# A change to a kernel

A Trainium2 kernel in raw Bass. Each change is traced through the code before it is run; then its result is given, and at the end why.

## The inputs

From the reference program:

~~~python
D_MODEL = 1024
BATCH = 1
SEQ = 512
DEPTH = 1
D_CONV = 512
CONV_K = 3
N_HEADS = 8
HEAD_DIM = 64
D_ATTN = N_HEADS * HEAD_DIM
N_IDX_HEADS = 8
IDX_DIM = 64
TOPK_MAX = 256
Q_BLOCK = 128
N_BUCKETS = 32
MAX_EXACT = 16
MAX_DISTANCE = 128
D_FF = -(-8 * D_MODEL // (3 * 256)) * 256
EPS = 1e-6
PROJ_SIZES = (
    D_CONV, D_CONV, D_CONV,
    D_ATTN, HEAD_DIM, HEAD_DIM,
    N_IDX_HEADS * IDX_DIM, IDX_DIM,
    N_IDX_HEADS,
    D_MODEL, D_MODEL,
)
N_PROJ = int(sum(PROJ_SIZES))
PROJ_SPLITS = [int(v) for v in np.cumsum(PROJ_SIZES)[:-1]]
QK_NOPE_DIM = 64
QK_ROPE_DIM = 32
V_HEAD_DIM = 64
Q_LORA_RANK = 384
KV_LORA_RANK = 256
ROPE_BASE = 10000.0
QK_DIM = QK_NOPE_DIM + QK_ROPE_DIM
ATTN_WIDTH = N_HEADS * V_HEAD_DIM
CONV_CHANNELS = 512
CONV_KERNEL = 31
N_GROUPS = 4
EXPERTS_PER_GROUP = 8
TOP_K_IN_GROUP = 2
D_EXPERT = 128
SPLIT_POINTS = tuple(int(v) for v in np.cumsum([Q_LORA_RANK, KV_LORA_RANK, QK_ROPE_DIM, 2 * CONV_CHANNELS]))
def setup_inputs(seed=0):
    out = dict(first_inputs(seed))
    for name, value in second_inputs(seed + 1).items():
        if name != "x":
            out[name + "_2"] = value
    return out
def setup_inputs(seed=0):
    import zlib
    import numpy as np
    out = dict(_drawn_inputs(seed))
    spreads = {}
    factors = {'b_gate': 8.0,
     'g_ffn': 3.578,
     'ada_b_2': 3.328,
     'norm1_g_2': 8.0,
     'norm2_g_2': 5.184,
     'q_norm_g_2': 8.0,
     'kv_norm_g_2': 8.0,
     'conv_b_2': 8.0,
     'conv_ln_g_2': 8.0,
     'conv_ln_b_2': 8.0,
     'router_group_b_2': 8.0,
     'router_expert_b_2': 7.902,
     'final_norm_g_2': 2.764}
    for name, (base, spread) in spreads.items():
        noise = np.random.default_rng([zlib.crc32(name.encode()), seed]).standard_normal(out[name].shape)
        drawn = base * np.exp(spread * noise) if base else spread * noise
        out[name] = __import__('jax').numpy.asarray(drawn.astype(out[name].dtype))
    for name, factor in factors.items():
        out[name] = (out[name] * factor).astype(out[name].dtype)
    return out
~~~

## The kernel

This version passes the check below. Parts that the changes do not touch are left out, as marked.

~~~python
from contextlib import ExitStack
import numpy as np
import concourse.bass as bass
from concourse import mybir
F32 = mybir.dt.float32
F32R = mybir.dt.float32r
I32 = mybir.dt.int32
ALU = mybir.AluOpType
ACT = mybir.ActivationFunctionType
AX = mybir.AxisListType
P = 128
D = 1024
SEQ = 512
NB = SEQ // P
DC = D // P
H = 8
HD = 64
# ... lines 18 to 23 left out
Q_RANK, KV_RANK, ROPE = 384, 256, 32
QC, KC = Q_RANK // P, KV_RANK // P
QK_DIM = HD + ROPE
TAPS = 31
CC = 512 // P
G, E = 4, 8
# ... lines 30 to 35 left out
SLABS = (
    [("kv_ikw", DC, 256)] + [("iq", DC, 256)] * 2 + [("q", DC, 256)] * 2
    + [("conv_c", DC, 256)] * 2 + [("conv_x", DC, 256)] * 2 + [("conv_b", DC, 256)] * 2
    + [("gate_a", DC, 256)] * 4 + [("branch_a", CC, 512)] * 2 + [("gate_b", DC, 256)] * 4
    + [("branch_b", CC, 512)] * 2 + [("w_out", DC, 256)] * 4
# ... lines 41 to 47 stand in the diff
for _n, (_name, _, _) in enumerate(SLABS):
    FIRST.setdefault(_name, _n)
NS = len(SLABS)
ADA_SLABS = 6 * D // 256
FFN2 = FIRST["ffn_up"] + FH + DC
TILE, JOB = {}, {}
def _number(table, names):
    n = 0
    for name, count in names:
        table[name] = n
        n += count
_number(TILE, [
# ... lines 60 to 66 stand in the diff
    ("attn_2", 2 * NB * H), ("ln_mean", 1), ("ln_var", 1), ("norm_4", 1), ("router", 1),
    ("combine", 1), ("norm_out", 1)])
SPLIT = {}
# ... lines 70 to 86 left out
NORMS = {name: n for n, name in enumerate(
    ["norm_1", "norm_2", "norm_3", "norm_x", "norm_q", "norm_kv", "ln_var", "norm_4", "norm_out"])}
def squares_done(name, part):
    k = NORMS[name]
# ... lines 91 to 109 stand in the diff
_t = 0
for _n, (_name, _, _) in enumerate(SLABS):
# ... lines 112 to 118 left out
def build(nc, a, out):
    ctx = ExitStack()
    with ctx:
        def sem(name):
            return ctx.enter_context(nc.semaphore(name))
# ... lines 124 to 129 left out
        tmp = sbuf("tmp", [P, 2, SEQ])
        square = sbuf("square", [P, 2, SEQ])
        rstd = sbuf("rstd", [P, 2, SEQ])
        pos_row = sbuf("pos_row", [P, SEQ])
        gate = sbuf("gate", [P, 2, SEQ])
# ... lines 135 to 140 left out
        h_hi = sbuf("h_hi", [P, DC, SEQ], F32R)
        h_lo = sbuf("h_lo", [P, DC, SEQ], F32R)
# ... lines 143 to 194 left out
                              ("prob_t2", [P, 2, SEQ], F32)])
# ... lines 196 to 202 stand in the diff
               ("router_hi", [P, DC, G + G * E], F32R), ("router_lo", [P, DC, G + G * E], F32R),
               ("router_b", [P, G + G * E], F32), ("rt", [P, 14, NB, G * E], F32)])
        m = memory
        iq_t, score, work, bias = m["iq_t"], m["score"], m["work"], m["bias"]
        ik_t, q_t, k_t, v_t, v_rows_1 = m["ik_t"], m["q_t"], m["k_t"], m["v_t"], m["v_rows_1"]
        mask_1, y1, prob_t1, a_hi1, a_lo1 = m["mask_1"], m["y1"], m["prob_t1"], m["a_hi1"], m["a_lo1"]
        conv_in, conv_mid, strip_t = m["conv_in"], m["conv_mid"], m["strip_t"]
        ada_raw, gate_conv, f_hi, f_lo, ada_sum = m["ada_raw"], m["gate_conv"], m["f_hi"], m["f_lo"], m["ada_sum"]
        q_h, k_h, c_hi, c_lo = m["q_h"], m["k_h"], m["c_hi"], m["c_lo"]
        l_hi, l_lo, o_hi, o_lo, prob_t2 = m["l_hi"], m["l_lo"], m["o_hi"], m["o_lo"], m["prob_t2"]
        v_rows_2, u = m["v_rows_2"], m["u"]
        e_hi, e_lo, comb, comb_t = m["e_hi"], m["e_lo"], m["comb"], m["comb_t"]
        router_w, router_b, rt = m["router_w"], m["router_b"], m["rt"]
        router_hi, router_lo = m["router_hi"], m["router_lo"]
        rope_cos, rope_sin, pos_raw, turn, angle = (m["rope"][:, n, :] for n in range(5))
# ... lines 218 to 223 stand in the diff
            return col[:, COLUMNS[name] + n:COLUMNS[name] + n + width]
        ident, flip, ones = const("ident", P), const("flip", P), const("ones", P)
        cst_loaded, col_loaded, rel_loaded = sem("cst_loaded"), sem("col_loaded"), sem("rel_loaded")
        x_loaded = [sem(f"x_loaded{n}") for n in range(2)]
        x_again = [sem(f"x_again{n}") for n in range(2)]
        slab_full = [sem(f"slab_full{w}") for w in range(W)]
        hi_done, lo_done = sem("hi_done"), sem("lo_done")
        tile_done = sem("tile_done")
        bank_free = [sem(f"bank_free{b}") for b in range(8)]
# ... lines 233 to 236 left out
        normed, high = sem("normed"), sem("high")
        var_ready, rstd_ready = sem("var_ready"), sem("rstd_ready")
        split_done = sem("split_done")
        strip_sum, strip_stored, strip_turned = sem("strip_sum"), sem("strip_stored"), sem("strip_turned")
        bias_sum = sem("bias_sum")
        turned = sem("turned")
        dots_done, dots_used = sem("dots_done"), sem("dots_used")
        logits_done, probs_ready, probs_turned, pv_done = (
            sem("logits_done"), sem("probs_ready"), sem("probs_turned"), sem("pv_done"))
# ... lines 246 to 251 stand in the diff
            sem("router_loaded"), sem("router_split"), sem("routed"), sem("shift_ready"), sem("exp_ready"))
        weights_ready, weights_turned, comb_stored = (
            sem("weights_ready"), sem("weights_turned"), sem("comb_stored"))
        comb_full, comb_used = [sem(f"comb_full{w}") for w in range(2)], sem("comb_used")
        out_ready, stored = sem("out_ready"), sem("stored")
        step = sem("step")
        def width(n):
            return SLABS[n][1] * SLABS[n][2]
# ... lines 260 to 262 left out
        def runs(eng, n0, count, body, size=2):
# ... lines 264 to 272 left out
        def tile_is_done(eng, t, i=0, per=0):
            eng.wait_ge(tile_done, t + 1 + i * per)
        def tile_is_taken(eng, t, i=0, per=0):
            eng.wait_ge(bank_free[t % 4], t // 4 + 1 + i * (per // 4))
# ... lines 277 to 280 left out
                tile_is_done(eng, base_t + IN_ATTN["values", r // H])
# ... lines 282 to 285 left out
        def _(sp):
            def load_slab(n, i=0, per=0):
                if n >= W:
                    sp.wait_ge(lo_done, n - W + 1 + i * per)
                sp.dma_start(raw[:, n % W, 0:width(n)], a["wpack"][n + i * per][:, 0:width(n)]) \
                    .then_inc(slab_full[n % W], 16)
# ... lines 292 to 311 left out
            sp.wait_ge(split_done, SPLIT["conv_1"] + CC)
            sp.dma_start(strip_t[:], bass.AP(tensor=strip_dram, offset=0, ap=[[1, P], [GELEM, H], [1, SEQ]])) \
                .then_inc(strip_turned, 16)
            runs(sp, first_a, FIRST["w_out"] - first_a, load_slab)
            for half in range(2):
                for c in range(half * DC // 2, (half + 1) * DC // 2):
                    tile_is_taken(sp, TILE["branch_b"] + c)
                cs = slice(half * DC // 2, (half + 1) * DC // 2)
                sp.dma_start(x[:, cs, :], x_dram[:, cs, :]).then_inc(x_again[half], 16)
                load_slab(FIRST["w_out"] + 2 * half)
                load_slab(FIRST["w_out"] + 2 * half + 1)
            for half in range(2):
                n0, s0 = FIRST["ffn_up"] + half * (FH + DC), half * (FH + 2)
                down = n0 + FH
                def up(n, i=0, per=0, n0=n0, s0=s0):
# ... lines 327 to 349 left out
            tile_is_done(sp, TILE["conv_out"] + DC - 1)
# ... lines 351 to 365 stand in the diff
                for d in range(4):
                    load_slab(n0 + E + d, i, E + 4)
# ... lines 368 to 375 left out
        def _(pool):
            def low_part(n, i=0, per=0):
# ... lines 378 to 387 stand in the diff
        @block.scalar
        def _(act):
            def high_part(n, i=0, per=0, tiles=0):
                act.wait_ge(slab_full[n % W], 16 * (n // W + 1) + i * (per // W * 16))
                if n >= W:
                    act.wait_ge(tile_done, TILE_END[n - W] + i * tiles)
                act.copy(whi[:, n % W, 0:width(n)], raw[:, n % W, 0:width(n)]).then_inc(hi_done, 1)
            def root(name):
                k = NORMS[name]
# ... lines 397 to 404 stand in the diff
                        act.copy(hi[:, c, :], tmp[:, c % 2, :]).then_inc(high, 1)
                    else:
                        act.activation(hi[:, c, :], tmp[:, c % 2, :], ACT.Identity,
                                       bias=ada[:, shift + c:shift + c + 1]).then_inc(high, 1)
            def take(out_ap, t, func, bias=0.0, i=0, per=0):
                tile_is_done(act, t, i, per)
                act.activation(out_ap, bank[t % 4][:], func, bias=bias).then_inc(bank_free[t % 4], 1)
            def attention(base_j, base_t, prob_t, first, full, gate_slab, take_gate):
                for r in range(NB * H + 1):
                    if r < NB * H:
                        blk, h = r // H, r % H
                        w = SEQ if full else P * (blk + 1)
                        job_is_taken(act, base_j + attn_jobs(r, "logits"))
                        act.activation(square[:, r % 2, 0:w], square[:, r % 2, 0:w], ACT.Exp,
                                       bias=neg_max[:, r % 2:r % 2 + 1], scale=-1.0,
                                       accum_out=sums[:, blk, h:h + 1]).then_inc(probs_ready, 1)
                    if r >= 1:
                        s = r - 1
                        w = SEQ if full else P * (s // H + 1)
                        act.wait_ge(probs_turned, first + s + 1)
# ... lines 425 to 427 left out
                        act.copy(prob_t[:, s % 2, 0:w], bank[4 + j % 4][:, 0:w]).then_inc(bank_free[4 + j % 4], 1)
# ... lines 429 to 432 left out
            def after(n, i=0, per=0, tiles=0):
                name, k = SLABS[n][0], n - FIRST[SLABS[n][0]]
                if name == "iq" and k == 1:
                    for d in range((NB - 1) * H):
# ... lines 437 to 440 left out
                        act.activation(gate[:, d % 2, 0:w], bank[4 + j % 4][:, 0:w], ACT.Relu) \
                            .then_inc(bank_free[4 + j % 4], 1)
                elif name == "gate_a":
                    for c in (2 * k, 2 * k + 1):
                        take(y1[:, c, :], TILE["gate_a"] + c, ACT.Sigmoid, column("b_gate", c))
# ... lines 446 to 451 stand in the diff
                    act.activation(c_act[:], column("c", 0, DC), ACT.Silu).then_inc(c_ready, 1)
# ... lines 453 to 462 left out
                elif n == FFN2 + FH + DC - 1:
                    act.wait_ge(angles_ready, 1)
                    act.activation(rope_sin, angle, ACT.Sin).then_inc(rope_ready, 1)
                    act.activation(rope_cos, turn, ACT.Sin).then_inc(rope_ready, 1)
# ... lines 467 to 481 stand in the diff
                        tile_is_done(act, t)
                        act.copy(k_h[0:HD, 2 * q, :], bank[t % 4][0:HD, :])
                        act.copy(k_h[0:HD, 2 * q + 1, :], bank[t % 4][HD:P, :]).then_inc(bank_free[t % 4], 1)
                    for blk in range(NB * k):
                        take(v_rows_2[:, blk, :], TILE["w_ukv"] + 4 + blk, ACT.Copy)
                elif name == "gate_conv" and k == 0:
                    act.wait_ge(heads_ready, 3)
                    attention(JOB["attn_2"], TILE["attn_2"], prob_t2, NB * H, True, n,
                              lambda c, t: take(gate_conv[:, c, :], t, ACT.Sigmoid))
# ... lines 491 to 516 stand in the diff
                    tile_is_taken(act, t - 3 if e >= 2 else t - 3 - 8, i, tiles)
# ... lines 518 to 520 left out
            act.wait_ge(col_loaded, 16)
            root("norm_1")
            highs(DC, h_hi)
            up, moe = FIRST["ffn_up"], FIRST["moe_up"]
# ... lines 525 to 539 left out
            for n in range(FIRST["latents"], moe):
# ... lines 541 to 553 stand in the diff
        @block.tensor
        def _(pe):
            def tile_bank(t, i=0, per=0):
                if t >= 4:
                    pe.wait_ge(bank_free[t % 4], t // 4 + i * (per // 4))
                return bank[t % 4]
            def job_bank(j):
                if j >= 4:
                    pe.wait_ge(bank_free[4 + j % 4], j // 4)
                return bank[4 + j % 4]
            def product(t, n, c0, rhs, i=0, per=0, tiles=0, ready=None):
                ps = tile_bank(t, i, tiles)
                hi, lo = parts(n)
                kc = SLABS[n][1]
                for k in range(kc):
                    if ready is not None:
                        pe.wait_ge(split_done, ready + k + 1 + i * per)
                    x_hi, x_lo = rhs(k)
                    wh, wl = hi[:, k, c0:c0 + P], lo[:, k, c0:c0 + P]
                    pe.matmul(ps[:], wh, x_hi, start=(k == 0), stop=False)
                    pe.matmul(ps[:], wl, x_hi, start=False, stop=False)
                    mm = pe.matmul(ps[:], wh, x_lo, start=False, stop=(k == kc - 1))
                mm.then_inc(tile_done, 1)
# ... lines 577 to 592 left out
            def chunks(hi, lo):
                return lambda k: (hi[:, k, :], lo[:, k, :])
# ... lines 595 to 617 left out
                    ps = tile_bank(base_t + IN_ATTN["gate", c])
# ... lines 619 to 628 left out
            def attention(base_j, base_t, prob_t, first, full, gate_slab, q, k, v):
# ... lines 630 to 651 left out
                def turn_rows(blk):
                    t = base_t + IN_ATTN["turned", blk]
                    tile_is_taken(pe, base_t + IN_ATTN["values", blk])
                    b = tile_bank(t)
                    for c in range(CC):
                        mm = pe.transpose(b[:, c * P:(c + 1) * P], tmp[:, blk % 2, c * P:(c + 1) * P], ident)
                    mm.then_inc(tile_done, 1)
                logits(0)
                logits(1)
                for r in range(NB * H):
# ... lines 662 to 675 stand in the diff
            sum_squares("norm_1")
# ... lines 677 to 684 left out
            for s in range(NB):
                mm = pe.transpose(b[:, s * HD:(s + 1) * HD], v_t[HD:P, s * P:(s + 1) * P], ident[HD:P, HD:P])
# ... lines 687 to 759 left out
            for blk in range(NB):
# ... lines 761 to 763 left out
                for k in range(KC):
# ... lines 765 to 768 left out
                    mm = pe.matmul(ps[:], x_lo, hi[:, k, :], start=False, stop=(k == KC - 1))
                mm.then_inc(tile_done, 1)
            pe.wait_ge(heads_ready, 3)
            for t in (4, 5, 6, 7):
                tile_is_taken(pe, TILE["w_ukv"] + t)
            attention(JOB["attn_2"], TILE["attn_2"], prob_t2, NB * H, True, FIRST["gate_conv"],
# ... lines 775 to 798 stand in the diff
            sum_squares("norm_4")
# ... lines 800 to 821 left out
                            product(TILE["moe"] + 2 * e + q, n0 + e, q * P, h, i, 0, tiles)
# ... lines 823 to 841 left out
        def _(dve):
            class Steps:
                n, i, per = 0, 0, 0
            def link(ins):
                Steps.n += 1
                ins.then_inc(step, 1)
                dve.wait_ge(step, Steps.n + Steps.i * Steps.per)
# ... lines 849 to 859 left out
            def take(ins, t, i=0, per=0):
                ins.then_inc(bank_free[t % 4], 1)
                tile_is_taken(dve, t, i, per)
# ... lines 863 to 865 left out
            def split(src, hi, lo):
                link(dve.tensor_copy(hi, src))
                dve.tensor_tensor(lo, src, hi.bitcast(F32), ALU.subtract).then_inc(split_done, 1)
            def squares(name, c, count, src, gain=None, parts=square):
                if c == 0 and parts is square and NORMS[name]:
                    dve.wait_ge(summed, 2 * NORMS[name])
                part = parts[:, 0 if c == 0 else 1, :]
                ins = (dve.tensor_tensor(part, src, src, ALU.mult) if gain is None else
                       dve.scalar_tensor_tensor(part, src, gain, src, ALU.mult, ALU.mult))
                if c == count - 1:
                    ins.then_inc(squared, 1)
                    return
                if c:
                    link(ins)
                    ins = dve.tensor_tensor(parts[:, 0, :], parts[:, 0, :], part, ALU.add)
                if c == count - 2:
                    ins.then_inc(squared, 1)
                    dve.wait_ge(squared, squares_done(name, 0))
                else:
                    link(ins)
            def root_of(name, wait=True):
                k = NORMS[name]
                dve.reciprocal(rstd[:, k % 2, :], rstd[:, k % 2, :]).then_inc(var_ready, 1)
                if wait:
                    dve.wait_ge(rstd_ready, k + 1)
            def variance(name, count):
# ... lines 892 to 894 left out
                take_job(dve.tensor_scalar(rstd[:, k % 2, :], bank[4 + j % 4][:], 1.0 / (count * P), EPS,
# ... lines 896 to 902 stand in the diff
                    ins = (dve.tensor_tensor(lo[:, c, :], t, t_hi, ALU.subtract) if shift is None else
                           dve.scalar_tensor_tensor(lo[:, c, :], t, ada[:, shift + c:shift + c + 1], t_hi,
                                                    ALU.add, ALU.subtract))
                    ins.then_inc(split_done, 1)
                for c in range(count):
# ... lines 908 to 918 stand in the diff
                tile_is_done(dve, t, i, per)
                return bank[t % 4]
            def attention_logits(r, base_j, first, full):
# ... lines 922 to 925 left out
                dve.wait_ge(logits_done, first + r + 1)
# ... lines 927 to 1006 left out
                    link(dve.scalar_tensor_tensor(sc[:, w - P:w], const("after", P), FILL, sc[:, w - P:w],
                                                  ALU.mult, ALU.add))
            link(dve.tensor_scalar(mask_1[:, 0:P], const("after", P), NEG, None, ALU.mult))
# ... lines 1010 to 1021 left out
            def advance(work_left, n):
                for _ in range(n):
                    next(work_left, None)
# ... lines 1025 to 1054 left out
            for hh in range(H):
                j = JOB["bias"] + hh
# ... lines 1057 to 1068 stand in the diff
                    dve.wait_ge(x_again[c // (DC // 2)], 16)
                take(dve.tensor_tensor(x[:, c, :], x[:, c, :], tile(t)[:], ALU.add), t)
# ... lines 1071 to 1075 left out
            def modulation(s, i=0, per=0, slot=0):
                dve.wait_ge(ada_full[slot], 16 * (s // 2 + 1) + i * (per // 2 * 16))
# ... lines 1078 to 1162 left out
            def rotate(t, rows):
                take(dve.tensor_copy(turn[0:rows, :], tile(t)[0:rows, :]), t)
                link(dve.stream_shuffle(angle[0:rows, :], turn[0:rows, :],
                                        [(r + ROPE // 2) % ROPE for r in range(ROPE)]))
                link(dve.tensor_tensor(turn[0:rows, :], turn[0:rows, :], rope_cos[0:rows, :], ALU.mult))
                link(dve.tensor_tensor(angle[0:rows, :], angle[0:rows, :], rope_sin[0:rows, :], ALU.mult))
# ... lines 1169 to 1176 left out
            for c in range(CC):
                t = TILE["glu_a"] + c
# ... lines 1179 to 1186 stand in the diff
                            link(dve.tensor_scalar(dst, src, w_tap, column("conv_b", c), ALU.mult, ALU.add))
                        elif tap < TAPS - 1:
                            link(dve.scalar_tensor_tensor(dst, src, w_tap, dst, ALU.mult, ALU.add))
                        else:
                            dve.scalar_tensor_tensor(dst, src, w_tap, dst, ALU.mult, ALU.add).then_inc(conv_done, 1)
# ... lines 1192 to 1246 stand in the diff
                                              ALU.mult, ALU.add), t)
                squares("norm_4", c, DC, x[:, c, :])
            dve.wait_ge(router_loaded, 32)
            link(dve.tensor_copy(router_hi[:], router_w[:]))
# ... lines 1251 to 1256 stand in the diff
                return t.to_broadcast([P, NB, n])
            def first_best(values, best, n, key, out_ap):
                link(dve.tensor_tensor(key, values, wide(best, n), ALU.is_equal))
# ... lines 1260 to 1265 stand in the diff
            b = bank[4 + j % 4][:, 0:NB * 36].rearrange("p (b e) -> p b e", b=NB)
# ... lines 1267 to 1271 left out
            dve.tensor_tensor(small(0, G), logits_g, wide(best, G), ALU.subtract).then_inc(shift_ready, 1)
# ... lines 1273 to 1286 left out
            dve.wait_ge(exp_ready, 2)
# ... lines 1288 to 1292 left out
            link(dve.reciprocal(scale_w, scale_w))
# ... lines 1294 to 1326 stand in the diff
def bucket_of(distance):
# ... lines 1328 to 1346 left out
    w_uq, w_ukv = v["w_uq_2"][0], v["w_ukv_2"][0]
# ... lines 1348 to 1350 left out
    def put(n, blocks):
        kc, c = SLABS[n][1:]
        dst = pack[n, :, :kc * c].reshape(P, kc, c)
        c0 = 0
        for b in blocks:
            dst[:, :, c0:c0 + b.shape[1]] = b.reshape(kc, P, b.shape[1]).transpose(1, 0, 2)
            c0 += b.shape[1] if b.shape[1] % HD == 0 else P - c0 % P
    count = {}
# ... lines 1359 to 1363 left out
        elif name in ("iq", "q", "conv_c", "conv_x", "conv_b", "gate_a", "gate_b"):
            first = at_in[{"conv_b": 0, "conv_c": 1, "conv_x": 2, "q": 3, "iq": 6, "gate_a": 9, "gate_b": 10}[name]]
            put(n, [w_in[:, first + k * c:first + (k + 1) * c]])
        elif name in ("branch_a", "branch_b", "w_out"):
# ... lines 1368 to 1376 left out
        elif name in ("glu_a", "glu_b", "gate_attn", "gate_conv"):
# ... lines 1378 to 1385 left out
        elif name in ("conv_out", "o_attn", "w_out_2"):
# ... lines 1387 to 1402 left out
    order = ["g_mix", "b_gate", "conv_w", "g_ffn", "g_final", "c_2", "ada_b_2", "norm1_g_2", "norm2_g_2",
             "q_norm_g_2", "kv_norm_g_2", "conv_w_2", "conv_b_2", "conv_ln_g_2", "conv_ln_b_2", "final_norm_g_2"]
# ... lines 1405 to 1428 left out
~~~

## The check

Each version is built for the chip and then run in the instruction-level simulator with its race detector on. The run must end, and the outputs must be finite and agree with the reference within bounds. A version can fail by a data race, a semaphore race, a deadlock, NaN or inf, wrong values, a read of memory that it has not written, or a refusal by the build. The simulator fills memory that was never written with NaN and refuses most reads of bytes that still belong to an earlier tile. The race detector takes semaphore waits and drains, with what follows from them, as order. Queue order serves between TensorE's matmuls and transposes, except in the row-tile case below; on another engine it does not order a compute instruction's write after an earlier compute instruction's read, whatever the distance. It also counts as data races, when nothing orders them, two engines on one PSUM bank and 32-partition quadrant, reads included; two matmuls from different row tiles of one tiling mode into one bank and quadrant; and two Pool instructions in which different Q7 cores both read or both write the same 16 partitions, the cores being counted from each operand's start partition. A wait on an engine's compute instruction covers its earlier compute instructions. Most reads of SBUF or PSUM bytes last written under another tensor's name are refused, padding included.

## Change 1, to the kernel above

~~~diff
--- before.py
+++ after.py
@@ -41,7 +41,7 @@
     + ([("ffn_up", DC, 256)] * FH + [("ffn_down", FH, 128)] * DC) * 2
     + [("latents", DC, 256)] * 3 + [("glu_b", DC, 256)] * 2 + [("glu_a", DC, 256)] * 2
     + [("w_uq", QC, 384)] * 2 + [("w_ukv", KC, 512)] * 2 + [("gate_conv", DC, 256)] * 4
-    + [("o_attn", CC, 256), ("gate_attn", DC, 256)] * 4 + [("conv_out", CC, 512)] * 2
+    + [("gate_attn", DC, 256), ("o_attn", CC, 256)] * 4 + [("conv_out", CC, 512)] * 2
     + [("w_out_2", DC, 256)] * 4 + ([("moe_up", DC, 256)] * E + [("moe_down", E, 256)] * 4) * G
 )
 FIRST = {}
@@ -60,7 +60,8 @@
     ("kv_ikw", 2), ("iq", 4), ("q", 4), ("conv_c", 4), ("conv_x", 4), ("conv_b", 4), ("gate_a", 8),
     ("branch_a", 8), ("attn_1", DC + 2 * NB), ("branch_b", 8), ("w_out", 8),
     ("ffn_up_0", 2 * FH), ("ffn_down_0", DC), ("ffn_up_1", 2 * FH), ("ffn_down_1", DC),
-    ("latents", 6), ("glu_b", 4), ("glu_a", 4), ("w_uq", 6), ("w_ukv", 8), ("attn_2", DC + 2 * NB), ("o_and_gate", 16), ("conv_out", 8), ("w_out_2", 8), ("moe", 24 * G)])
+    ("latents", 6), ("glu_b", 4), ("glu_a", 4), ("w_uq", 6), ("w_ukv", 8), ("attn_2", DC + 2 * NB),
+    ("gate_and_o", 16), ("conv_out", 8), ("w_out_2", 8), ("moe", 24 * G)])
 _number(JOB, [
     ("norm_1", 1), ("strip", 2), ("v_rows", 1), ("iw_rows", 1), ("dots", (NB - 1) * H), ("bias", H),
     ("attn_1", 2 * NB * H), ("norm_2", 1), ("ada", 1), ("norm_3", 1), ("norm_x", 1), ("norm_q", 1), ("norm_kv", 1),
@@ -91,19 +92,23 @@
     side_by_side = {("norm_3", 1): 1, ("norm_x", 0): -1}
     return 2 * k + part + 1 + side_by_side.get((name, part), 0)
 TILES_OF = {"kv_ikw": 2, "branch_a": 4, "branch_b": 4, "conv_out": 4, "ffn_down": 1, "w_uq": 3, "w_ukv": 4}
-PER_STEP = DC * DC // (NB * H)
+PER_STEP = [1 if r >= (NB - 1) * H and r % 2 == 0 else 2 for r in range(NB * H)]
+GATE_LEFT = DC * DC - sum(PER_STEP)
 def attention_tiles():
-    order, done_in = [], [[] for _ in range(NB * H)]
+    order, done_in, unit = [], [[] for _ in range(NB * H)], 0
     for r in range(NB * H):
-        for unit in range(r * PER_STEP, (r + 1) * PER_STEP):
-            if unit % DC == DC - 1:
-                order.append(("gate", unit // DC))
-                done_in[r].append(unit // DC)
+        for _ in range(PER_STEP[r]):
+            unit += 1
+            if unit % DC == 0:
+                order.append(("gate", unit // DC - 1))
+                done_in[r].append(unit // DC - 1)
         if r and r % H == 0:
             order.append(("values", r // H - 1))
         if r % H == 4 and r > H:
             order.append(("turned", r // H - 1))
-    order += [("values", NB - 1), ("turned", NB - 1)]
+    order += [("values", NB - 1), ("turned", NB - 1), ("gate", DC - 1)]
+    assert unit + GATE_LEFT == DC * DC and unit // DC == DC - 1
+    done_in[NB * H - 1].append(DC - 1)
     return {key: n for n, key in enumerate(order)}, done_in
 IN_ATTN, GATE_DONE = attention_tiles()
 TILE_END = []
@@ -196,7 +201,7 @@
         memory.update(made)
         base_3.enter_context(nc.sbuf_tensor("place_3b", [P, size // 4], F32))
         stage([("v_rows_2", [P, NB, H * HD], F32),
-               ("u", [P, CC + 1, SEQ + TAPS - 1], F32)])
+               ("u", [P, CC + 2, SEQ + TAPS - 1], F32)])
         base_3.close()
         stage([("e_hi", [P, E, SEQ], F32R), ("e_lo", [P, E, SEQ], F32R), ("comb", [P, 2, SEQ], F32),
                ("comb_t", [G * E, SEQ], F32), ("router_w", [P, DC, G + G * E], F32),
@@ -218,6 +223,9 @@
         bank = [ctx.enter_context(nc.psum_tensor(f"bank{b}", [P, 512], F32)) for b in range(8)]
         strip_dram = nc.dram_tensor("strip_dram", [H, GELEM], F32)
         comb_dram = nc.dram_tensor("comb_dram", [G * E, SEQ], F32)
+        conv_place = [0, 1, 2, CC + 1]
+        def convolved(c):
+            return u[:, conv_place[c], TAPS - 1:]
         def const(name, width=1):
             return cst[:, CONST[name]:CONST[name] + width]
         def column(name, n=0, width=1):
@@ -246,6 +254,7 @@
         pos_loaded, angles_ready, rope_ready = sem("pos_loaded"), sem("angles_ready"), sem("rope_ready")
         heads_ready = sem("heads_ready")
         pads_ready = sem("pads_ready")
+        pool_step, pool_conv_done = sem("pool_step"), sem("pool_conv_done")
         conv_done, mean_done, scaled, silu_done = (
             sem("conv_done"), sem("mean_done"), sem("scaled"), sem("silu_done"))
         router_loaded, router_split, routed, shift_ready, exp_ready = (
@@ -351,15 +360,16 @@
             sp.dma_start(router_w[:], a["router_w"]).then_inc(router_loaded, 16)
             sp.dma_start(router_b[:], a["router_b"].to_broadcast([P, G + G * E])).then_inc(router_loaded, 16)
             n0 = FIRST["moe_up"]
-            load_slab(n0)
-            load_slab(n0 + 1)
+            for e in range(4):
+                load_slab(n0 + e)
             job_is_taken(sp, JOB["combine"])
             sp.dma_start(comb_dram.ap(), comb_t[:]).then_inc(comb_stored, 16)
             sp.wait_ge(comb_stored, 16)
             def moe_group(i, first):
                 for e in range(E):
+                    if not (first and e < 4):
+                        load_slab(n0 + e, i, E + 4)
                     if not (first and e < 2):
-                        load_slab(n0 + e, i, E + 4)
                         sp.wait_ge(comb_used, e - 1 + i * E)
                     row = comb_dram.ap()[e:e + 1, :] if first else comb_dram.ap()[bass.ds(e + i * E, 1), :]
                     sp.dma_start(comb[:, e % 2, :], row.to_broadcast([P, SEQ])).then_inc(comb_full[e % 2], 16)
@@ -378,10 +388,37 @@
                 pool.wait_ge(hi_done, n + 1 + i * per)
                 pool.tensor_tensor(wlo[:, n % W, 0:width(n)], raw[:, n % W, 0:width(n)],
                                    whi[:, n % W, 0:width(n)].bitcast(F32), ALU.subtract).then_inc(lo_done, 1)
+            def taps():
+                c = CC - 1
+                tile_is_taken(pool, TILE["glu_a"] + c)
+                dst = convolved(c)
+                for tap in range(TAPS):
+                    src, w_tap = u[:, c + 1, tap:tap + SEQ], column("conv_w_2", tap * CC + c)
+                    if tap == 0:
+                        ins = pool.tensor_scalar(dst, src, w_tap, column("conv_b", c), ALU.mult, ALU.add)
+                    else:
+                        ins = pool.scalar_tensor_tensor(dst, src, w_tap, dst, ALU.mult, ALU.add)
+                    if tap == TAPS - 1:
+                        ins.then_inc(pool_conv_done, 1)
+                    else:
+                        ins.then_inc(pool_step, 1)
+                        pool.wait_ge(pool_step, tap + 1)
+                    yield
+            pool.wait_ge(col_loaded, 16)
+            taps_left = taps()
             n = 0
             while n < NS:
+                if SLABS[n][0] == "gate_conv":
+                    low_part(n)
+                    for _ in range(9 if n > FIRST["gate_conv"] else 4):
+                        next(taps_left)
+                    if n == FIRST["gate_conv"] + 3:
+                        assert next(taps_left, None) is None
+                    n += 1
+                    continue
                 count = 1
-                while n + count < NS and width(n + count) == width(n):
+                while width(n + count if n + count < NS else n) == width(n) and n + count < NS \
+                        and SLABS[n + count][0] != "gate_conv":
                     count += 1
                 runs(pool, n, count, low_part)
                 n += count
@@ -397,8 +434,8 @@
                 act.wait_ge(var_ready, k + 1)
                 act.activation(rstd[:, k % 2, :], rstd[:, k % 2, :], ACT.Sqrt).then_inc(rstd_ready, 1)
             made = [0]
-            def highs(count, hi, shift=None):
-                for c in range(count):
+            def highs(count, hi, shift=None, start=0):
+                for c in range(start, start + count):
                     made[0] += 1
                     act.wait_ge(normed, made[0])
                     if shift is None:
@@ -446,6 +483,10 @@
                 elif name == "gate_b" and k == 0:
                     attention(JOB["attn_1"], TILE["attn_1"], prob_t1, 0, False, n,
                               lambda c, t: take(x[:, c, :], t, ACT.Sigmoid, column("b_gate", DC + c)))
+                elif name == "branch_b":
+                    highs(CC, h_hi, start=CC * k)
+                elif name == "conv_out":
+                    highs(CC, h_hi, start=CC * k)
                 elif name == "w_out" and k == 3:
                     root("norm_2")
                     highs(DC, h_hi)
@@ -467,15 +508,22 @@
                     root("norm_3")
                     highs(DC, h_hi, shift=0)
                     root("norm_x")
-                elif name == "latents" and k == 2:
-                    root("norm_q")
-                    highs(QC, l_hi)
-                    root("norm_kv")
-                    highs(KC, l_hi[:, QC:, :])
                 elif name == "glu_b":
                     act.wait_ge(pads_ready, 1)
                     for c in (2 * k, 2 * k + 1):
                         take(u[:, c + 1, TAPS - 1:], TILE["glu_b"] + c, ACT.Sigmoid)
+                    if k == 0:
+                        root("norm_q")
+                        highs(QC, l_hi)
+                    else:
+                        root("norm_kv")
+                        highs(KC, l_hi[:, QC:, :])
+                elif name == "w_uq":
+                    for q in range(2):
+                        t, head = TILE["w_uq"] + 3 * k + q, 4 * k + 2 * q
+                        tile_is_done(act, t)
+                        act.copy(q_h[0:HD, head, :], bank[t % 4][0:HD, :])
+                        act.copy(q_h[0:HD, head + 1, :], bank[t % 4][HD:P, :]).then_inc(bank_free[t % 4], 1)
                 elif name == "w_ukv":
                     for q in range(4 - 4 * k):
                         t = TILE["w_ukv"] + q
@@ -491,26 +539,20 @@
                 elif name == "gate_attn":
                     k //= 2
                     for c in (2 * k, 2 * k + 1):
-                        t = TILE["o_and_gate"] + 4 * k + c % 2
+                        t = TILE["gate_and_o"] + 4 * k + c % 2
                         if k:
-                            tile_is_taken(act, t - 4)
-                        else:
-                            act.wait_ge(probs_ready, 2 * NB * H)
-                            tile_is_taken(act, TILE["attn_2"] + IN_ATTN["turned", NB - 1])
-                        take(gate[:, c % 2, :], t + 2, ACT.Sigmoid)
+                            tile_is_taken(act, t - 2)
+                        take(gate[:, c % 2, :], t, ACT.Sigmoid)
                     if k == 1:
                         root("ln_var")
                         for c in range(CC):
                             act.wait_ge(scaled, c + 1)
-                            act.activation(u[:, c, TAPS - 1:], u[:, c, TAPS - 1:], ACT.Silu,
+                            act.activation(convolved(c), convolved(c), ACT.Silu,
                                            bias=column("conv_ln_b", c), scale=column("conv_ln_g", c)) \
                                 .then_inc(silu_done, 1)
                 elif name == "w_out_2" and k == 3:
                     root("norm_4")
                     highs(DC, h_hi, shift=3 * DC)
-                    for v, n_v in ((0, G), (1, E)):
-                        act.wait_ge(shift_ready, v + 1)
-                        act.activation(rt[:, v, :, 0:n_v], rt[:, v, :, 0:n_v], ACT.Exp).then_inc(exp_ready, 1)
                 elif name == "moe_up":
                     e = k
                     t = TILE["moe"] + 2 * e
@@ -541,13 +583,18 @@
                 if SLABS[n][0] != "gate_conv":
                     high_part(n + W)
                 after(n)
-            def moe_group(i, per, tiles, count):
+            def moe_group(i, per, tiles, count, first=False):
                 for k in range(E + 4):
                     if k < count:
                         high_part(moe + W + k, i, per, tiles)
                     if k < E:
                         after(moe + k, i, per, tiles)
-            with act.Fori(0, G - 1) as i:
+                    if first and k == 0:
+                        for v, n_v in ((0, G), (1, E)):
+                            act.wait_ge(shift_ready, v + 1)
+                            act.activation(rt[:, v, :, 0:n_v], rt[:, v, :, 0:n_v], ACT.Exp).then_inc(exp_ready, 1)
+            moe_group(0, 0, 0, E + 4, True)
+            with act.Fori(1, G - 1) as i:
                 moe_group(i, E + 4, 24, E + 4)
             moe_group(G - 1, E + 4, 24, E + 4 - W)
             root("norm_out")
@@ -662,14 +709,18 @@
                     turn_probs(r)
                     if r + 2 < NB * H:
                         logits(r + 2)
-                    for _ in range(PER_STEP):
+                    for _ in range(PER_STEP[r]):
                         next(gate_work)
                     if r >= 1:
                         values(r - 1)
                     if r % H == 4 and r > H:
                         turn_rows(r // H - 1)
                 values(NB * H - 1)
+                for _ in range(GATE_LEFT // 2):
+                    next(gate_work)
                 turn_rows(NB - 1)
+                for _ in gate_work:
+                    pass
             def half_rows(hh):
                 return slice(HD * (hh % 2), HD * (hh % 2 + 1))
             pe.wait_ge(cst_loaded, 16)
@@ -775,24 +826,24 @@
                       lambda hh, blk: q_h[0:QK_DIM, hh, blk * P:(blk + 1) * P],
                       lambda hh, w: k_h[0:QK_DIM, hh, 0:w],
                       lambda hh, s: v_rows_2[:, s, hh * HD:(hh + 1) * HD])
-            for blk in range(NB):
-                tile_is_taken(pe, TILE["attn_2"] + IN_ATTN["turned", blk])
             for k in range(4):
-                n = FIRST["o_attn"] + 2 * k
-                t = TILE["o_and_gate"] + 4 * k
+                n = FIRST["gate_attn"] + 2 * k
+                t = TILE["gate_and_o"] + 4 * k
                 slab(n)
                 for q in range(2):
-                    product(t + q, n, q * P, chunks(o_hi, o_lo))
+                    product(t + q, n, q * P, h)
+                if k == 0:
+                    b = job_bank(JOB["ln_mean"])
+                    pe.wait_ge(conv_done, CC - 1)
+                    pe.wait_ge(pool_conv_done, 1)
+                    for c in range(CC):
+                        mm = pe.matmul(b[:], ones, convolved(c), start=(c == 0), stop=(c == CC - 1))
+                    mm.then_inc(mean_done, 1)
+                    tile_is_taken(pe, TILE["attn_2"] + IN_ATTN["turned", NB - 1])
                 slab(n + 1)
                 for q in range(2):
-                    product(t + 2 + q, n + 1, q * P, h)
+                    product(t + 2 + q, n + 1, q * P, chunks(o_hi, o_lo))
                 if k == 0:
-                    b = job_bank(JOB["ln_mean"])
-                    for c in range(CC):
-                        pe.wait_ge(conv_done, c + 1)
-                        mm = pe.matmul(b[:], ones, u[:, c, TAPS - 1:], start=(c == 0), stop=(c == CC - 1))
-                    mm.then_inc(mean_done, 1)
-                if k == 1:
                     sum_squares("ln_var")
             dense("conv_out", "conv_out", chunks(c_hi, c_lo), ready=SPLIT["conv_2"])
             dense("w_out_2", "w_out_2", h, ready=SPLIT["merged_2"])
@@ -896,7 +947,7 @@
                                            ALU.mult, ALU.add), j)
                 root_of(name)
             made = [0]
-            def normalized(name, first, count, src, gain, hi, lo, shift=None):
+            def two_parts(first, count, put, hi, lo, shift=None):
                 def low(c):
                     dve.wait_ge(high, made[0] + c + 1)
                     t, t_hi = tmp[:, c % 2, :], hi[:, c, :].bitcast(F32)
@@ -908,11 +959,13 @@
                     if c >= 2:
                         low(c - 2)
                         dve.wait_ge(split_done, first + c - 1)
-                    normalize(name, src(c), gain(c), tmp[:, c % 2, :]).then_inc(normed, 1)
+                    put(c, tmp[:, c % 2, :]).then_inc(normed, 1)
                 low(count - 2)
                 low(count - 1)
                 dve.wait_ge(split_done, first + count)
                 made[0] += count
+            def normalized(name, first, count, src, gain, hi, lo, shift=None):
+                two_parts(first, count, lambda c, slot: normalize(name, src(c), gain(c), slot), hi, lo, shift)
             def normalize(name, src, gain, out_ap):
                 return dve.scalar_tensor_tensor(out_ap, src, gain, rstd[:, NORMS[name] % 2, :], ALU.mult, ALU.mult)
             def tile(t, i=0, per=0):
@@ -1057,12 +1110,12 @@
                 dve.wait_ge(bias_sum, hh + 1)
                 take_job(dve.tensor_copy(bias[:, hh, :], bank[4 + j % 4][:]), j)
             attention(JOB["attn_1"], TILE["attn_1"], 0, False, a_hi1, a_lo1)
-            for c in range(DC):
+            def merged_1(c, slot):
                 t = TILE["branch_b"] + c
                 tile_is_taken(dve, TILE["attn_1"] + IN_ATTN["gate", c])
-                take(dve.tensor_tensor(tmp[:, c % 2, :], x[:, c, :], tile(t)[:], ALU.mult), t)
-                link(dve.tensor_tensor(tmp[:, c % 2, :], tmp[:, c % 2, :], y1[:, c, :], ALU.add))
-                split(tmp[:, c % 2, :], h_hi[:, c, :], h_lo[:, c, :])
+                take(dve.tensor_tensor(slot, x[:, c, :], tile(t)[:], ALU.mult), t)
+                return dve.tensor_tensor(slot, slot, y1[:, c, :], ALU.add)
+            two_parts(SPLIT["merged_1"], DC, merged_1, h_hi, h_lo)
             for c in range(DC):
                 t = TILE["w_out"] + c
                 if c % (DC // 2) == 0:
@@ -1179,8 +1232,8 @@
                 tile_is_taken(dve, TILE["glu_b"] + c)
                 take(dve.tensor_tensor(u[:, c + 1, TAPS - 1:], u[:, c + 1, TAPS - 1:], tile(t)[:], ALU.mult), t)
             def convolution():
-                for c in range(CC):
-                    dst = u[:, c, TAPS - 1:]
+                for c in range(CC - 1):
+                    dst = convolved(c)
                     for tap in range(TAPS):
                         src, w_tap = u[:, c + 1, tap:tap + SEQ], column("conv_w_2", tap * CC + c)
                         if tap == 0:
@@ -1192,55 +1245,47 @@
                             dve.wait_ge(conv_done, c + 1)
                         yield
             taps = convolution()
-            def two_heads(dst, h0, t):
-                b = tile(t)
-                dve.tensor_copy(dst[0:HD, h0, :], b[0:HD, :])
-                take(dve.tensor_copy(dst[0:HD, h0 + 1, :], b[HD:P, :]), t)
             for half in range(2):
-                t = TILE["w_uq"] + 3 * half
-                for q in range(2):
-                    two_heads(q_h, 4 * half + 2 * q, t + q)
-                rotate(t + 2, P)
+                rotate(TILE["w_uq"] + 3 * half + 2, P)
                 for q in range(4):
                     ins = dve.tensor_tensor(q_h[HD:QK_DIM, 4 * half + q, :], turn[32 * q:32 * (q + 1), :],
                                             angle[32 * q:32 * (q + 1), :], ALU.add)
                 ins.then_inc(heads_ready, 1)
                 dve.wait_ge(heads_ready, 2 + half)
-            advance(taps, 60)
             def mask(blk):
                 link(dve.tensor_scalar(gate[:, blk % 2, :], pos_row[:], pos_col[:, blk:blk + 1], NEG, ALU.is_gt, ALU.mult))
             attention(JOB["attn_2"], TILE["attn_2"], NB * H, True, o_hi, o_lo, before=mask,
-                      between=lambda: advance(taps, 2))
-            advance(taps, 200)
+                      between=lambda: advance(taps, 3))
+            advance(taps, TAPS * CC)
             def gated(k):
                 for c in (2 * k, 2 * k + 1):
-                    t = TILE["o_and_gate"] + 4 * k + c % 2
-                    tile_is_taken(dve, t + 2)
+                    t = TILE["gate_and_o"] + 4 * k + 2 + c % 2
+                    tile_is_taken(dve, t - 2)
                     take(dve.tensor_tensor(q_h[:, c, :], gate[:, c % 2, :], tile(t)[:], ALU.mult), t)
-            gated(0)
             mean = prob_t2[:, 0, :]
             j = JOB["ln_mean"]
             dve.wait_ge(mean_done, 1)
             take_job(dve.tensor_scalar(mean, bank[4 + j % 4][:], 1.0 / (CC * P), None, ALU.mult), j)
             for c in range(CC):
-                link(dve.tensor_tensor(u[:, c, TAPS - 1:], u[:, c, TAPS - 1:], mean, ALU.subtract))
-                squares("ln_var", c, CC, u[:, c, TAPS - 1:])
-            gated(1)
+                link(dve.tensor_tensor(convolved(c), convolved(c), mean, ALU.subtract))
+                squares("ln_var", c, CC, convolved(c))
+            gated(0)
             variance("ln_var", CC)
             for c in range(CC):
-                dve.tensor_tensor(u[:, c, TAPS - 1:], u[:, c, TAPS - 1:], rstd[:, NORMS["ln_var"] % 2, :],
-                                  ALU.mult).then_inc(scaled, 1)
-            gated(2)
+                dve.tensor_tensor(convolved(c), convolved(c), rstd[:, NORMS["ln_var"] % 2, :], ALU.mult) \
+                    .then_inc(scaled, 1)
+            gated(1)
             for c in range(CC):
                 dve.wait_ge(silu_done, c + 1)
-                split(u[:, c, TAPS - 1:], c_hi[:, c, :], c_lo[:, c, :])
+                split(convolved(c), c_hi[:, c, :], c_lo[:, c, :])
+            gated(2)
             gated(3)
-            for c in range(DC):
+            def merged_2(c, slot):
                 t = TILE["conv_out"] + c
                 tile_is_taken(dve, TILE["attn_2"] + IN_ATTN["gate", c])
-                take(dve.tensor_tensor(tmp[:, c % 2, :], gate_conv[:, c, :], tile(t)[:], ALU.mult), t)
-                link(dve.tensor_tensor(tmp[:, c % 2, :], tmp[:, c % 2, :], q_h[:, c, :], ALU.add))
-                split(tmp[:, c % 2, :], h_hi[:, c, :], h_lo[:, c, :])
+                take(dve.tensor_tensor(slot, gate_conv[:, c, :], tile(t)[:], ALU.mult), t)
+                return dve.tensor_tensor(slot, slot, q_h[:, c, :], ALU.add)
+            two_parts(SPLIT["merged_2"], DC, merged_2, h_hi, h_lo)
             for c in range(DC):
                 t = TILE["w_out_2"] + c
                 take(dve.scalar_tensor_tensor(x[:, c, :], tile(t)[:], ada[:, 2 * DC + c:2 * DC + c + 1], x[:, c, :],
@@ -1251,6 +1296,17 @@
             dve.tensor_tensor(router_lo[:], router_w[:], router_hi[:].bitcast(F32), ALU.subtract).then_inc(router_split, 1)
             variance("norm_4", DC)
             normalized("norm_4", SPLIT["h4"], DC, lambda c: x[:, c, :], lambda c: mod[:, 1, c:c + 1], h_hi, h_lo, shift=3 * DC)
+            def hidden(e, i=0):
+                t = TILE["moe"] + 2 * e
+                tile_is_taken(dve, t, i, 24)
+                take(dve.tensor_tensor(tmp[:, e % 2, :], gate[:, e % 2, :], tile(t + 1, i, 24)[:], ALU.mult),
+                     t + 1, i, 24)
+            def weighted(e, i=0):
+                dve.wait_ge(comb_full[e % 2], 16 * (e // 2 + 1) + i * (E // 2 * 16))
+                dve.tensor_tensor(tmp[:, e % 2, :], tmp[:, e % 2, :], comb[:, e % 2, :], ALU.mult) \
+                    .then_inc(comb_used, 1)
+                dve.wait_ge(comb_used, e + 1 + i * E)
+                split(tmp[:, e % 2, :], e_hi[:, e, :], e_lo[:, e, :])
             def small(v, n):
                 return rt[:, v, :, 0:n]
             def wide(t, n):
@@ -1260,6 +1316,7 @@
                 link(dve.tensor_tensor(key, key, const("ramp", n).unsqueeze(1).to_broadcast([P, NB, n]), ALU.mult))
                 link(dve.tensor_reduce(small(13, 1), key, AX.X, ALU.max))
                 link(dve.tensor_tensor(out_ap, key, wide(small(13, 1), n), ALU.is_equal))
+            hidden(0)
             dve.wait_ge(routed, 1)
             j = JOB["router"]
             logits_g, logits_e = small(3, G), small(4, G * E)
@@ -1294,33 +1351,31 @@
             link(dve.tensor_tensor(top, top, wide(scale_w, E), ALU.mult))
             dve.tensor_tensor(four, top.unsqueeze(2).to_broadcast([P, NB, G, E]),
                               group.unsqueeze(3).to_broadcast([P, NB, G, E]), ALU.mult).then_inc(weights_ready, 1)
+            hidden(1)
             dve.wait_ge(weights_turned, 1)
             j = JOB["combine"]
             dve.tensor_copy(comb_t[:], bank[4 + j % 4][0:G * E, :]).then_inc(bank_free[4 + j % 4], 1)
-            def moe_group(i, last):
+            def moe_group(i, first, last):
                 for e in range(E):
-                    t = TILE["moe"] + 2 * e
-                    tile_is_taken(dve, t, i, 24)
-                    take(dve.tensor_tensor(tmp[:, e % 2, :], gate[:, e % 2, :], tile(t + 1, i, 24)[:], ALU.mult),
-                         t + 1, i, 24)
-                    dve.wait_ge(comb_full[e % 2], 16 * (e // 2 + 1) + i * (E // 2 * 16))
-                    dve.tensor_tensor(tmp[:, e % 2, :], tmp[:, e % 2, :], comb[:, e % 2, :], ALU.mult) \
-                        .then_inc(comb_used, 1)
-                    dve.wait_ge(comb_used, e + 1 + i * E)
-                    split(tmp[:, e % 2, :], e_hi[:, e, :], e_lo[:, e, :])
+                    if not (first and e < 2):
+                        hidden(e, i)
+                        weighted(e, i)
                 for c in range(DC):
                     t = TILE["moe"] + 2 * E + c
                     take(dve.scalar_tensor_tensor(x[:, c, :], tile(t, i, 24)[:], ada[:, 5 * DC + c:5 * DC + c + 1],
                                                   x[:, c, :], ALU.mult, ALU.add), t, i, 24)
                     if last:
                         squares("norm_out", c, DC, x[:, c, :])
-            base = Steps.n
-            with dve.Fori(0, G - 1) as i:
-                Steps.i, Steps.per = i, E
-                moe_group(i, False)
+            weighted(0)
+            weighted(1)
+            moe_group(0, True, False)
+            base = Steps.n - E
+            with dve.Fori(1, G - 1) as i:
+                Steps.n, Steps.i, Steps.per = base, i, E
+                moe_group(i, False, False)
             assert Steps.n - base == E
             Steps.n, Steps.i, Steps.per = base + (G - 1) * E, 0, 0
-            moe_group(G - 1, True)
+            moe_group(G - 1, False, True)
             variance("norm_out", DC)
             for c in range(DC):
                 normalize("norm_out", x[:, c, :], column("final_norm_g", c), x[:, c, :]).then_inc(out_ready, 1)
~~~

### Trace

1. The hunks, in order.
 - SLABS puts `gate_attn` before `o_attn`; TILE renames `o_and_gate` to `gate_and_o`.
 - `PER_STEP` becomes a list, and gate tile 7 moves to the end of `IN_ATTN`.
 - `u` grows from CC+1 to CC+2 rows. `conv_place` and `convolved` choose the output rows. `pool_step` and `pool_conv_done` are new semaphores.
 - SP loads four MoE slabs before the combine store.
 - Pool runs the taps of convolution channel block 3 between the `gate_conv` low parts.
 - ScalarE: `highs` gains `start` and is called after `branch_b` and `conv_out`. norm_q and norm_kv move under `glu_b`, two head copies move here, gate waits are removed, and the router Exp moves into the first MoE group.
 - PE: the gate tail, the gate/o order and the place of ln_mean change.
 - VectorE: `two_parts` serves both merges, the convolution covers three blocks, `gated` is reordered, and MoE splits into `hidden` and `weighted`.

2. Attention schedule. `PER_STEP` is 1 at r = 24, 26, 28, 30 and 2 elsewhere: 28*2+4 = 60, so `GATE_LEFT` = 4 and 60//8 = 7; the asserts hold. The order is g0 g1 v0 g2 | t0 g3 v1 g4 | t1 g5 v2 t2 | g6 v3 t3 g7. Does PE issue it that way? Unit 56 ends g6 at r = 29. After `values(31)` come two units, `turn_rows(3)`, then the last two units, so v3, t3, g7 agree.

3. g7 has position 15, bank 3, and starts as the second unit of r = 29. It needs t2 (position 11, same bank) taken by VectorE. Can PE block for ever there? `logits(31)` is issued before that unit, so VectorE can reach row 31. The line that takes t2 is left out; nothing printed makes it later than that. ScalarE's loop has r = 32, where only s = 31 is valid, so an index by s takes g7 after the last prob copy. That line is also left out. No fault is shown.

4. Pool taps. `next` runs 4+9+9+9 = 31 = TAPS times and the 32nd call returns None, so the assert holds. Each of taps 0 to 29 increments `pool_step`, and Pool waits for tap+1 before the next tap rereads dst. This meets the Trainium skill's GPSIMD warning that consecutive Pool instructions are no barrier. Operands are in SBUF and the scalars are [P,1]. Source is u row 4, destination row 5. VectorE reads rows 1 to 3 and writes rows 0 to 2. Is row 4 complete? `tile_is_taken(pool, TILE["glu_a"] + c)` with c = 3 waits for its multiply, and the pad writes are VectorE or earlier work behind `pads_ready`. PE waits `conv_done` 3 and `pool_conv_done` 1 before reading all four rows. Row 5 adds 542*4 = 2168 bytes per partition; the total cannot be formed from the printed lines.

5. Gate buffer. Removed for k = 0 are the waits on `probs_ready` and t3. Could ScalarE overwrite a mask that VectorE still reads? ScalarE has already waited `job_is_taken` for logits 31 before its Exp, and that Exp consumes the masked row, so the mask reads precede it. For k > 0, t-2 is the o tile of k-1 with the same c%2, which `gated(k-1)` takes while reading that slot. This closes.

6. `two_parts` for merged_1. VectorE: at c = 0 and 1 it takes branch_b tiles 0 and 1 and increments `normed`. At c = 2 it first runs `low(0)`, which does `dve.wait_ge(high, made[0] + c + 1)`. So branch_b tiles 2 and 3 are not taken until ScalarE has run `highs` for c = 0 and 1. Formerly `split` did both parts on VectorE with no ScalarE in the chain.

7. Where does ScalarE run those highs? In `after(n)` for `branch_b`: k = 0 does c 0..3. The printed loop from latents on has `high_part(n + W)` ahead of `after(n)`, and `moe_group` has the same order. The loop for the early slabs is among the lines left out; if it has that order, `high_part(branch_b0 + W)` precedes the first highs.

8. Which slab is branch_b0 + W? SLABS has branch_b0, branch_b1, w_out0..3. The increments use `per // W` with per 12. The first MoE group runs `high_part(moe + W)` before the router Exp that the combine depends on, while SP preloads e < 4, so W is at most 3 for that to work. W = 2 gives w_out0, W = 3 gives w_out1. `high_part` begins with `act.wait_ge(slab_full[n % W], ...)`, so ScalarE waits for that slab's load.

9. When does SP load it? The unchanged half loop runs `tile_is_taken(sp, TILE["branch_b"] + c)` for c = 0..3, then the x reload, then `load_slab(FIRST["w_out"])` and the next. So w_out0 and w_out1 load only after tile 3 is taken.

10. Does the chain close on itself? SP waits for VectorE to take tiles 2 and 3. VectorE, at c = 2, waits for `high` of c = 0. ScalarE waits for w_out0 or w_out1 before reaching those highs. SP has not issued that load. No other line increments `high` for merged_1 or loads that slab. With W = 3, gate_b3 + W is w_out0, so ScalarE is stuck even before `after(branch_b0)` in whichever order that function comes. Only W = 2 with an early loop calling `after` first would escape: the highs for 0..3 would then let VectorE take tile 3.

11. Same test for `conv_out`. ScalarE's `high_part(conv_out0 + W)` waits for four conv_out tiles done, which four banks allow without VectorE advancing. VectorE takes 0 and 1 before the highs, and 2 and 3 after those of c = 0 and 1. SP's printed wait on `conv_out` precedes the router load, not w_out_2, so no such cycle appears here. Slots: `low(c-2)` and the wait on `split_done` precede each rewrite of tmp[c%2].

12. MoE. SP's loads of n0+2 and n0+3 need low parts of at most n0+1 when W = 2, which come from high parts at w_out_2. `hidden(0)` and `hidden(1)` use tmp slots 0 and 1, and `weighted` finishes both before `hidden(2)`. Steps: E links per group, base shifted by E and the Fori begun at 1, so the counts agree.

13. Ranking. Steps 6 to 10 give a cycle among SP, VectorE and ScalarE at the first merge, long before any output and independent of timing. It rests on ScalarE's early loop having the order of its printed sibling, or on W = 3. No race or illegal operand was found ahead of it. The forecast is a hang.

Verdict before the run: it deadlocks (chance of passing: 22 in 100).

### Result

The version was refused by the build.

~~~text
ValueError: I-705: Engine Pool is invalid for TensorScalarPtr instruction. Must be DVE. A scalar_tensor_tensor runs only on the Vector engine (DVE), and the compiler refuses the program. Use nc.vector.scalar_tensor_tensor
  line 1481, in kernel: build(nc, aps, out)
  line 385, in build: @block.gpsimd
  line 414, in _: next(taps_left)
  line 400, in taps: ins = pool.scalar_tensor_tensor(dst, src, w_tap, dst, ALU.mult, ALU.add)
~~~

## Trying a fix

The message refuses `pool.scalar_tensor_tensor` in `taps`: its TensorScalarPtr instruction must be on DVE. Line 400 is that call, reached through `next(taps_left)` at line 414. Tap 0 issued `pool.tensor_scalar` with its two column scalars and was not refused; tap 1 is the first to take the `else` branch. Step 4 checked memories, scalar shapes and waits, but not the engine of the opcode. The change set it off by copying VectorE's fused tap to Pool. A repair that keeps block 3 there needs a multiply, an add and a scratch row. `rstd` slot 1 serves without more space: norm_kv used it, ln_var uses slot 0, and norm_4 takes slot 1 only later. The scratch write, its read and the next tap each need a wait. No other printed Pool line has this opcode.

~~~diff
--- before.py
+++ after.py
@@ -398,10 +398,13 @@
                         ins = pool.tensor_scalar(dst, src, w_tap, column("conv_b", c), ALU.mult, ALU.add)
                     else:
-                        ins = pool.scalar_tensor_tensor(dst, src, w_tap, dst, ALU.mult, ALU.add)
+                        part = rstd[:, NORMS["norm_kv"] % 2, :]
+                        pool.tensor_scalar(part, src, w_tap, None, ALU.mult).then_inc(pool_step, 1)
+                        pool.wait_ge(pool_step, 2 * tap)
+                        ins = pool.tensor_tensor(dst, dst, part, ALU.add)
                     if tap == TAPS - 1:
                         ins.then_inc(pool_conv_done, 1)
                     else:
                         ins.then_inc(pool_step, 1)
-                        pool.wait_ge(pool_step, tap + 1)
+                        pool.wait_ge(pool_step, 2 * tap + 1)
                     yield
             pool.wait_ge(col_loaded, 16)
~~~

Both replacement opcodes already occur on Pool. The count is 1 after tap 0, 2*tap after each product and 2*tap+1 after each sum; the last sum increments `pool_conv_done`. The glu_a wait likely covers norm_kv's reads of the scratch row, and `mean_done` orders norm_4 after Pool. A left-out use of `rstd` slot 1 that nothing orders against Pool's taps would be a new race. The larger risk is the cycle of steps 6 to 10 at `branch_b`, likely if ScalarE's early loop calls `high_part` before `after`. Chance of passing: 38 in 100.

The patched version deadlocked.

~~~text
DeadlockException: Deadlock detected!
simulate(): machine quiescent with 42 timeline(s) still parked — deadlock:
  core 0 I-1212: parked on SemWait { wait: SyncWait { sync_type: semaphore, id: 108, ant_name: Some("slab_full1"), wait_mode: sem_ge_imm, wait_value: Some(192), wait_reg: None }, receive_overhead_ns: 4 }
  core 0 I-125: parked on SemWait { wait: SyncWait { sync_type: semaphore, id: 112, ant_name: Some("bank_free0"), wait_mode: sem_ge_imm, wait_value: Some(15), wait_reg: None }, receive_overhead_ns: 0 }
  core 0 I-3720: parked on DeviceAcquire { device: Engine { engine: PE, component: WAIT_STAGE }, role: OTHER, parts: DeviceParts { mask: 65535, mode: 0 } }
  core 0 I-3720: parked on SemWait { wait: SyncWait { sync_type: semaphore, id: 112, ant_name: Some("bank_free0"), wait_mode: sem_ge_imm, wait_value: Some(15), wait_reg: None }, receive_overhead_ns: 29 }
[cut]
~~~

### A second try, on top of the first

The first fault is gone, since Pool's taps now build, and the run shows the one it hid: the cycle of steps 6 to 10. I-1212 waits for `slab_full1` at 192 = 16*(11+1), which with W = 2 is slab 23, w_out0. `bank_free0` at 15 is SP's wait for branch_b tile 2, number 56, in I-125, and PE's for tile 6 in I-3720. VectorE takes tile 2 only after `low(0)`, whose `high` comes from ScalarE, likely held in `high_part` of w_out0. SP loads that slab only after tiles 0 to 3 are taken. VectorE's own line is not shown; the list is cut. `two_parts` with `highs` in `after` set it off. The repair can free the load from these waits. They protect only the `x` reload, so SP is the place and both merges stay.

~~~diff
--- before.py
+++ after.py
@@ -324,10 +324,10 @@
             runs(sp, first_a, FIRST["w_out"] - first_a, load_slab)
             for half in range(2):
+                load_slab(FIRST["w_out"] + 2 * half)
+                load_slab(FIRST["w_out"] + 2 * half + 1)
                 for c in range(half * DC // 2, (half + 1) * DC // 2):
                     tile_is_taken(sp, TILE["branch_b"] + c)
                 cs = slice(half * DC // 2, (half + 1) * DC // 2)
                 sp.dma_start(x[:, cs, :], x_dram[:, cs, :]).then_inc(x_again[half], 16)
-                load_slab(FIRST["w_out"] + 2 * half)
-                load_slab(FIRST["w_out"] + 2 * half + 1)
             for half in range(2):
                 n0, s0 = FIRST["ffn_up"] + half * (FH + DC), half * (FH + 2)
~~~

Slabs 23 and 24 now wait only for low parts 21 and 22. ScalarE then reaches highs 0 to 3, VectorE takes tiles 2 and 3, PE finishes 6 and 7, and highs 4 to 7 follow. Slab 26 waits for low part 24, whose high part precedes highs 4 to 7. The `x` reloads keep their waits. Still open are the `rstd` scratch row and `hidden(0)` before `routed`: if PE's left-out order puts the weight transposes before the first MoE tiles, that hangs. Chance of passing: 62 in 100.

The patched version passed the check.

The patched version, not run on a chip, ends with right values and no race. That bears out the `rstd` scratch row and clears the doubt about `hidden(0)`, and with it a guess at PE's left-out order. ScalarE's early order was also guessed; the run fits it but does not show it. The two patches together cure both faults. They give up only the fused tap on Pool. Each `x` reload now also stands behind the loads of its pair of slabs. The second pair did not need moving, since highs 4 to 7 come after the high part of slab 24 and not of 25 or 26.

## Why change 1 failed

The deciding rule is the message's own: a `scalar_tensor_tensor` runs only on the Vector engine. Before the change every such call was a `dve` call, and the printed Pool compute was the `pool.tensor_tensor` of `low_part`.

The second fault has its own rule: a load must not wait for work that needs a later step of the engine waiting for that load. Before the change VectorE did both parts of the first merge with `split`, so `branch_b` tiles were taken without ScalarE.

On a chip. The build refuses this version, so no program exists and nothing reaches a chip.

The trace in hindsight. Step 4 went wrong. It passed the taps with "Operands are in SBUF and the scalars are [P,1]", so memory and shape were checked but not whether Pool has the instruction. Step 13 repeated it with "No race or illegal operand was found ahead of it", so its forecast of a hang failed for this version: the build refused the program first. The printed code gave the hint, since every other `scalar_tensor_tensor` is a `dve` call.

Step 3's bank is also wrong. The printed TILE counts put `attn_2` at 114 + 4*FH, so position 15 falls in bank 1, not 3; position 11 still shares it.

Steps 6 to 10 were borne out once Pool's taps could be built: the next run deadlocked at the first merge, with the W = 2 that step 8 allowed. The patched version loads each pair of `w_out` slabs before the waits on that half's `branch_b` tiles, and it passes.

To carry over. When a change moves work to another engine, check each instruction name against what that engine accepts before checking its operands and waits: a `scalar_tensor_tensor` moved from the Vector engine to Pool is refused at build, while `tensor_tensor` is accepted there. A refusal by the build does not clear a deadlock that the trace found behind it.
